# A change to a kernel

A Trainium2 kernel in Tile. Each change is traced through the code before it is run; then its result is given, and at the end why.

## The inputs

From the reference program:

~~~python
D_MODEL = 1024
BATCH = 1
SEQ = 1024
DEPTH = 1
CHUNK = 64
N_PAST_CHUNKS = 8
BAND = (N_PAST_CHUNKS + 1) * CHUNK
ATT_HEADS = 8
ATT_HEAD_DIM = 64
ATT_WIDTH = ATT_HEADS * ATT_HEAD_DIM
MAX_REL = 256
N_REL = 2 * MAX_REL + 1
DN_HEADS = 4
DN_HEAD_DIM = 128
DN_WIDTH = DN_HEADS * DN_HEAD_DIM
CONV_K = 4
D_FF = 4 * D_MODEL
EPS = 1e-6
SPLITS = [ATT_WIDTH, 2 * ATT_WIDTH, 3 * ATT_WIDTH,
          3 * ATT_WIDTH + 3 * DN_WIDTH,
          3 * ATT_WIDTH + 4 * DN_WIDTH,
          3 * ATT_WIDTH + 4 * DN_WIDTH + DN_HEADS]
IN_COLS = 3 * ATT_WIDTH + 4 * DN_WIDTH + 2 * DN_HEADS
kernel_name = "hymba_chunkattn_gdn_hybrid"
_drawn_inputs = setup_inputs
def setup_inputs(seed: int = 0) -> dict:
    key = jax.random.key(seed)
    ks = jax.random.split(key, 16)
    f32 = jnp.float32
    def nrm(k, shape, s):
        return jax.random.normal(k, shape, f32) * s
    x = nrm(ks[0], (BATCH, SEQ, D_MODEL), 1.0)
    mix_norm_gain = 1.0 + nrm(ks[1], (DEPTH, D_MODEL), 0.05)
    w_in = nrm(ks[2], (DEPTH, D_MODEL, IN_COLS), D_MODEL ** -0.5)
    att_q_gain = 1.0 + nrm(ks[3], (DEPTH, ATT_HEAD_DIM), 0.05)
    att_k_gain = 1.0 + nrm(ks[4], (DEPTH, ATT_HEAD_DIM), 0.05)
    rel_bias = nrm(ks[5], (DEPTH, ATT_HEADS, N_REL), 0.2)
    att_out_gain = 1.0 + nrm(ks[6], (DEPTH, ATT_WIDTH), 0.05)
    dn_conv_w = nrm(ks[7], (DEPTH, CONV_K, 3 * DN_WIDTH), CONV_K ** -0.5)
    dn_a_log = jnp.log(jax.random.uniform(ks[8], (DEPTH, DN_HEADS), f32, 1.0, 16.0))
    dt = jnp.exp(jax.random.uniform(ks[9], (DEPTH, DN_HEADS), f32,
                                    float(np.log(1e-3)), float(np.log(1e-1))))
    dn_dt_bias = dt + jnp.log(-jnp.expm1(-dt))
    dn_out_gain = 1.0 + nrm(ks[10], (DEPTH, DN_HEAD_DIM), 0.05)
    w_out = nrm(ks[11], (DEPTH, D_MODEL, D_MODEL), D_MODEL ** -0.5)
    ffn_norm_gain = 1.0 + nrm(ks[12], (DEPTH, D_MODEL), 0.05)
    w_ff1 = nrm(ks[13], (DEPTH, D_MODEL, D_FF), D_MODEL ** -0.5)
    w_ff2 = nrm(ks[14], (DEPTH, D_FF, D_MODEL), D_FF ** -0.5)
    return {"x": x, "mix_norm_gain": mix_norm_gain, "w_in": w_in,
            "att_q_gain": att_q_gain, "att_k_gain": att_k_gain, "rel_bias": rel_bias,
            "att_out_gain": att_out_gain, "dn_conv_w": dn_conv_w, "dn_a_log": dn_a_log,
            "dn_dt_bias": dn_dt_bias, "dn_out_gain": dn_out_gain, "w_out": w_out,
            "ffn_norm_gain": ffn_norm_gain, "w_ff1": w_ff1, "w_ff2": w_ff2}
def setup_inputs(seed=0):
    import zlib
    import numpy as np
    out = dict(_drawn_inputs(seed))
    spreads = {}
    factors = {'dn_out_gain': 2.783, 'att_k_gain': 2.688}
    for name, (base, spread) in spreads.items():
        noise = np.random.default_rng([zlib.crc32(name.encode()), seed]).standard_normal(out[name].shape)
        drawn = base * np.exp(spread * noise) if base else spread * noise
        out[name] = __import__('jax').numpy.asarray(drawn.astype(out[name].dtype))
    for name, factor in factors.items():
        out[name] = (out[name] * factor).astype(out[name].dtype)
    return out
~~~

## The kernel

This version passes the check below. Parts that the changes do not touch are left out, as marked.

~~~python
from contextlib import ExitStack
import concourse.bass as bass
import concourse.tile as tile
from concourse import bass_utils, mybir
from concourse.masks import make_identity
from concourse._compat import with_exitstack
F32 = mybir.dt.float32
F32R = mybir.dt.float32r
AF = mybir.ActivationFunctionType
ALU = mybir.AluOpType
AX = mybir.AxisListType
P = 128
SEQ = 1024
DM = 1024
NKT = DM // P
NT = SEQ // P
# ... lines 17 to 23 left out
DFF = 4 * DM
# ... lines 25 to 27 left out
AQ, AK, AV = 0, 512, 1024
DQ, DK, DV = 1536, 2048, 2560
# ... lines 30 to 47 stand in the diff
    tc: tile.TileContext,
    x: bass.AP,
# ... lines 50 to 65 left out
):
# ... lines 67 to 72 left out
    slots = {"x": 2, "jq": 2, "jv": 2, "jg": 2, "raw": 2, "cv": 5, "pp": 7, "dk": 8, "wr": 3, "on": 2, "wh": N_W,
             "u": 24, "wl": N_W}
    pools = {tag: mixer.enter_context(tc.tile_pool(name="pool_" + tag, bufs=n)) for tag, n in slots.items()}
    spool = mixer.enter_context(tc.tile_pool(name="spool", bufs=12))
    mpool = mixer.enter_context(tc.tile_pool(name="mpool", bufs=1))
    ps_a = mixer.enter_context(tc.tile_pool(name="ps_a", bufs=3, space=PS))
    ps_t = mixer.enter_context(tc.tile_pool(name="ps_t", bufs=2, space=PS))
    ps_o = mixer.enter_context(tc.tile_pool(name="ps_o", bufs=1, space=PS))
# ... lines 81 to 106 left out
    for t, pat, cm, base in ((tri_u, 1, -1, 0), (tri_s, -1, 1, -1)):
        nc.gpsimd.affine_select(
            out=t, in_=ones, pattern=[[pat, P]], compare_op=ALU.is_ge,
            fill=0.0, base=base, channel_multiplier=cm,
# ... lines 111 to 117 left out
    def rsqrt(st, ss, n, scale, eps, name, out=None):
# ... lines 119 to 124 left out
        r = small(st, name + "_r", n) if out is None else out
# ... lines 126 to 134 left out
    def split(src, hi, lo, hi_eng, lo_eng):
        a = nc.scalar.copy(hi, src) if hi_eng is nc.scalar else hi_eng.tensor_copy(hi, src)
        return a.ins, lo_eng.tensor_tensor(lo, src, hi.bitcast(F32), ALU.subtract).ins
    lo_turn = [0]
    def load_w(src, name, tags=("wh", "wl")):
        raw = page("wr", name + "_r")
        nc.sync.dma_start(out=raw, in_=src)
        hi = page(tags[0], name + "_h", F32R)
        lo = page(tags[1], name + "_l", F32R)
# ... lines 144 to 155 stand in the diff
    r_row, w_dk, squares = [None, None], [], [[None, None], [None, None]]
    u_low = [quarter(f"ul1_{i}", F32R) for i in range(2)]
    u = [[(page("u", f"uh{hf}_{k}", F32R), part(u_low[k // 4], k % 4) if hf else page("u", f"ul{hf}_{k}", F32R))
          for k in range(NKT)] for hf in range(2)]
    def load_xt(hf, k):
# ... lines 161 to 169 left out
        if not hf and not k:
            w_dk.append(load_w(w_in[0:P, DK:DK + 512], "wdk_0"))
        acc = squares[hf][k % 2]
        if acc is None:
            squares[hf][k % 2] = acc = page("pp", f"xs{hf}{k}")
            nc.scalar.activation(acc, raw, AF.Square)
        else:
            nc.scalar.activation(raw, raw, AF.Square)
            (nc.gpsimd if k % 2 else nc.vector).tensor_tensor(acc, acc, raw, ALU.add)
    for k in range(NKT):
        if k:
            w_dk.append(load_w(w_in[k * P:(k + 1) * P, DK:DK + 512], f"wdk_{k}"))
# ... lines 182 to 186 left out
    fgain = cpool.tile([P, NKT], F32, name="fgain")
    nc.sync.dma_start(out=fgain, in_=ffn_gain)
    gqk = mpool.tile([P, 3], F32, name="gqk")
    for i, src in enumerate((q_gain, k_gain)):
# ... lines 191 to 204 left out
    wab = mpool.tile([P, NKT, 8], F32, name="wab")
    nc.sync.dma_start(out=wab, in_=w_in[:, DAB:DAB + 8].rearrange("(k p) c -> p k c", p=P))
    wab2 = mpool.tile([P, NKT, 16], F32R, name="wab2")
    split(wab, wab2[:, :, 0:8], wab2[:, :, 8:16], nc.scalar, nc.vector)
    state = [mpool.tile([P, 4, P], F32, name=f"state{i}") for i in range(2)]
    q_dr = dram.tile([NT, 64, 2, 2, 512], F32, name="q_dr")
    k_dr = dram.tile([4, 2, P, SEQ], F32, name="k_dr")
    v_dr = dram.tile([NT, P, 512], F32, name="v_dr")
    dq_dr = dram.tile([NT, P, 4, P], F32, name="dq_dr")
    dv_dr = dram.tile([NT, P, 4, P], F32, name="dv_dr")
# ... lines 215 to 224 left out
        ps = bank(ps_t, f"{name}col{hf}")
# ... lines 226 to 230 left out
        ps = bank(ps_t, f"{name}row{hf}")
# ... lines 232 to 235 left out
    def interleave(*gens):
        done = [0.0] * len(gens)
        live = set(range(len(gens)))
# ... lines 239 to 248 left out
        ps = bank(ps_a, name)
# ... lines 250 to 253 left out
        ps = bank(ps_a, name)
# ... lines 255 to 264 left out
        ps = [bank(p, f"dk{hf}{ct}_ps") for ct, p in enumerate(pools)]
# ... lines 266 to 275 left out
        for hf in range(2):
# ... lines 277 to 309 left out
        for hf in range(2):
# ... lines 311 to 320 left out
        for hf in range(2):
# ... lines 322 to 327 left out
        ps = bank(ps_o, "abt")
# ... lines 329 to 361 left out
        return dict(beta=beta, edec=edec, br=br, br2=br2, nbr=nbr, ned=ned, gh=gh.bitcast(F32), gl=gl)
# ... lines 363 to 421 left out
    def decay(tag, n, ab, h4, msk, lhs, eng):
# ... lines 423 to 429 left out
        L = page(tag, n)
# ... lines 431 to 438 left out
    def delta_prep(kT, ab):
        for c in range(NT):
# ... lines 441 to 443 left out
            four_t(tp, head(kT[c]))
            ss = sumsq(page("pp", n + "_sq"), "p", tp, n)
            if c + 1 < NT:
                kt = page("pp", n + "_kt")
                nc.vector.tensor_tensor(b4(kt), b4(tp), bc_row(ab["edec"][:, 1, h4]), ALU.mult)
                nc.sync.dma_start(out=kt_dr[c], in_=kt)
            yield 500
            L = decay("pp", n + "_L", ab, h4, tri_s, tri_ur, nc.vector)
            r = rsqrt("p", ss, 4, 1.0, EPS, n)
            br, br2 = ab["br"][:, h4], ab["br2"][:, h4]
            nc.gpsimd.tensor_tensor(br, ab["beta"][:, h4], r, ALU.mult)
            nc.gpsimd.tensor_tensor(br2, br, r, ALU.mult)
            nc.gpsimd.tensor_tensor(ab["nbr"][:, h4], br2, ab["ned"][:, h4], ALU.mult)
            yield 500
            mp = bank(ps_d, n + "_m")
            four(mp, lambda h, hs: kT[c][:, hs], lambda h, hs: kT[c][:, hs])
            A = page("pp", n + "_A")
            for h in range(4):
                hs = slice(h * P, (h + 1) * P)
                nc.vector.scalar_tensor_tensor(
                    A[:, hs], mp[:, hs], ab["br2"][:, 4 * c + h:4 * c + h + 1], L[:, hs],
                    ALU.mult, ALU.mult)
            nc.sync.dma_start(out=a_dr[c], in_=A)
            yield 900
# ... lines 468 to 470 left out
        td = page("pp", "td")
        for c in range(NT):
# ... lines 473 to 479 left out
        yield 0
        for i in range(31):
# ... lines 482 to 488 left out
            yield 1000
        nc.vector.tensor_copy(ad, xd.rearrange("p r e -> p e r"))
# ... lines 491 to 496 stand in the diff
            for a in args[1:]:
                step(*a)
    def delta_low(b, W, tag):
        n = f"l{b}"
        W += [page("pp", f"{n}_w{i}") for i in range(2)]
        xa, s1 = page(tag, n + "_xa"), page(tag, n + "_s1")
        XA = xa.rearrange("p (c h e) -> p c h e", c=4, h=4)
        Y = [w.rearrange("p (c h e) -> p c h e", c=2, h=4) for w in W[-2:]]
        a4 = a_dr[4 * b:4 * b + 4].rearrange("c r (h e) -> c r h e", h=4)
        for i in range(2):
            nc.gpsimd.memset(W[-2 + i], 0.0)
        for c in range(4):
            q = 16 * b + 4 * c
            for k in range(4):
                nc.sync.dma_start(out=Y[c // 2][32 * k:32 * k + 32, c % 2, :, 32 * (k % 2):32 * (k % 2) + 32],
                                  in_=y_dr[q + k])
# ... lines 513 to 519 stand in the diff
            rs, rs2 = slice(r0, r0 + 32), slice(r0 + 32, r0 + 64)
# ... lines 521 to 527 stand in the diff
            held(places, lambda c, h, hs: nc.tensor.matmul(
                p2[rs, hs], XA[rs, c, h, :], s1[rs, hs], start=True, stop=True))
# ... lines 530 to 536 stand in the diff
        Y = b4(Yp)
        A = sa[:, 0:256].rearrange("p (h e) -> p h e", h=4)
        Yd = W[c // 2].rearrange("p (c h e) -> p c h e", c=2, h=4)[:, c % 2]
        nc.sync.dma_start(out=A[64:128], in_=a_dr[c].rearrange("r (h e) -> r h e", h=4)[64:128, :, 0:64])
# ... lines 541 to 547 stand in the diff
        for h in range(4):
# ... lines 549 to 555 stand in the diff
            nc.tensor.matmul(p4[0:64, hs], sa[0:64, hs], sa[0:64, 256 + h * 64:320 + h * 64],
# ... lines 557 to 563 stand in the diff
        h4 = slice(4 * c, 4 * c + 4)
        kT = kTs[c]
        S, S2 = state[c % 2], state[(c + 1) % 2]
        dq, dv, dg = (page(k, f"{n}_{k}") for k in ("jq", "jv", "jg"))
        for t, src in ((dq, dq_dr), (dv, dv_dr), (dg, dg_dr)):
            nc.sync.dma_start(out=b4(t), in_=src[c])
# ... lines 570 to 581 stand in the diff
                hs = slice(h * P, (h + 1) * P)
# ... lines 583 to 602 stand in the diff
                for h in range(4):
                    nc.vector.scalar_tensor_tensor(
                        S2[:, h, :], S[:, h, :], ab["edec"][:, 2, 4 * c + h:4 * c + h + 1],
# ... lines 606 to 622 stand in the diff
        qs = small("c", n + "_qs", 4)
# ... lines 624 to 635 stand in the diff
            nc.vector.tensor_tensor(o, o, po, ALU.add)
        else:
            nc.vector.tensor_copy(o, po)
        ss = sumsq(po, "c", o, n)
        nc.gpsimd.tensor_tensor(ss, ss, q2, ALU.mult)
        f = rsqrt("c", ss, 4, 1.0 / P, EPS, n)
# ... lines 642 to 677 stand in the diff
            return b
        def load_new(g):
            for i in range(2):
                b = bias_page("u" if g else "on", f"biasn{g}{i}")
# ... lines 682 to 685 left out
                new[g].append(b)
        def load_old(g):
            for i in range(4):
# ... lines 689 to 691 left out
                old[g].append(b)
        def load_keys(g, hf):
            for i in range(4):
# ... lines 695 to 698 left out
                keys[g][hf].append(k)
        def load_values(ts):
            for t in ts:
                tl = page("dk" if t < 2 else "wl", f"vt{t}")
                nc.gpsimd.tensor_copy(tl[:, 0:1], after[:, 0:1])
                nc.sync.dma_start(out=tl, in_=v_dr[t])
                vt.append(tl)
        def load_rest():
# ... lines 707 to 709 left out
            load_values(range(4, NT))
            load_keys(1, 0)
            load_keys(1, 1)
        keys, old, new, vt = [[[], []], [[], []]], [[], []], [[], []], []
# ... lines 714 to 716 left out
        tiles, outs = {}, {}
        def start(g, t):
            n = f"t{g}{t}"
            T = dict(n=n, k0=max(0, t - 4))
            T["kb"] = max(0, t - 1)
            if (g, t) == (1, 1):
                T["q"] = [page("on", f"{n}_q{m}", F32R) for m in range(2)]
                for r0 in (0, 64):
                    for m in range(2):
                        nc.sync.dma_start(out=T["q"][m].bitcast(F32)[r0:r0 + 64], in_=q_dr[t, :, m, g, :])
            else:
# ... lines 728 to 730 left out
                    nc.sync.dma_start(out=qf[r0:r0 + 64].rearrange("p (m c) -> p m c", m=2), in_=q_dr[t, :, :, g, :])
# ... lines 732 to 738 stand in the diff
            cost = 0
            for hf in range(2):
                a, b = max(ka, 4 * hf), min(kb, 4 * hf + 4)
                if a >= b:
                    continue
                k = keys[g][hf][i]
# ... lines 745 to 748 left out
                cost += max(214, (b - a) * 107)
            return cost
        def score(g, t, pp):
            T = tiles[g, t]
# ... lines 753 to 758 stand in the diff
                i = 2 * pp + e
                c = slice(e * 256 + 256 - wb, e * 256 + 256)
# ... lines 761 to 766 stand in the diff
                    i = 2 * pp + e
                    bk = bank(ps_a, f"{n}_sa{i}")
                    cost += product(g, T, i, bk, 0, k0, kb)
# ... lines 770 to 791 stand in the diff
                for j in range(nb):
                    c = e * 256 + 256 - (nb - j) * P
                    nc.tensor.transpose(tp[:, c:c + P], sb[:, c:c + P], ident)
# ... lines 795 to 804 stand in the diff
                        nc.tensor.transpose(tp[:, js], sa[e][:, js], ident)
# ... lines 806 to 814 stand in the diff
            na, nb = kb - k0, t + 1 - kb
            if pp == 0:
                T["po"] = bank(ps_o, n + "_o")
            po = T["po"]
            ta, tb = T["p"].pop(pp)
            for j in range(na + nb):
                for e in range(2):
                    h = 4 * g + 2 * pp + e
                    c = j * P if j < na else e * 256 + 256 - (na + nb - j) * P
                    nc.tensor.matmul(po[64 * e:64 * e + 64, pp * P:(pp + 1) * P], vt[k0 + j][:, 64 * h:64 * h + 64],
                                     (ta[e] if j < na else tb)[:, c:c + P], start=(j == 0), stop=(j == na + nb - 1))
        def finish(g, t):
            T = tiles.pop((g, t))
            n, sums, po = (T[k] for k in ("n", "sums", "po"))
            tot = small("t", n + "_tot", 4)
            if T["kb"] > T["k0"]:
# ... lines 831 to 834 left out
            if not g:
                if t % TPH == 0:
                    on = quarter(n + "_on")
                    outs.update((t + i, part(on, i)) for i in range(TPH))
            o = outs[t]
            ot = T["spare"][:, 0:256]
            nc.scalar.copy(ot, po[:, 0:256])
            po = bank(ps_t, n + "_on")
            for pp in range(2):
                nc.tensor.transpose(po[:, pp * P:(pp + 1) * P], ot[:, pp * P:(pp + 1) * P], ident)
# ... lines 845 to 853 left out
        def turn(t):
            o = outs.pop(t)
# ... lines 856 to 860 left out
                                    bc_row(again), ALU.mult)
# ... lines 862 to 905 stand in the diff
                    if (g, t) == (0, 2):
                        load_rest()
                    if (g, t) == (0, 6):
# ... lines 909 to 931 stand in the diff
            w.append([None] * NKT)
            for k in order:
                w[j][k] = load_w(w_out[k * P:(k + 1) * P, j * 512:(j + 1) * 512], f"wo{j}_{k}",
                                 (("wh", "u"), ("u", "wl"))[j])
        def mixed(hf):
            parts.append([None] * NKT)
            low = [quarter(f"ml1{b}", F32R) for b in range(2)] if hf else None
            for j, k in enumerate(order):
                src = part(mix[hf][k // 4], k % 4)
                hi = page("u" if hf else ("pp", "cv")[k // 4], f"mh{hf}{k}", F32R)
                lo = part(low[k // 4], k % 4) if hf else page("dk", f"ml{hf}{k}", F32R)
# ... lines 943 to 947 left out
                parts[hf][k] = hi, lo
        def rows(j, hf, acc):
            R[j, hf] = r = quarter(f"h{j}{hf}")
            for i in range(4):
                n = f"op{j}{hf}{i}"
                s = slice(i * P, (i + 1) * P)
# ... lines 954 to 960 stand in the diff
                    begun.append(nc.scalar.activation(acc, part(r, i), AF.Square).ins)
                else:
                    sq = page("wh", n + "_q")
                    nc.scalar.activation(sq, part(r, i), AF.Square)
                    nc.gpsimd.tensor_tensor(acc, acc, sq, ALU.add)
            nc.sync.dma_start(out=h_dr[j, hf], in_=q4(r))
            for i in range(4):
                nc.scalar.mul(part(r, i), part(r, i), fgain[:, 4 * j + i:4 * j + i + 1])
# ... lines 969 to 983 stand in the diff
        return t.rearrange("p (k c) -> p k c", k=2)
    def ff1(R, started, psw, pools):
# ... lines 986 to 988 left out
        begun, held = {}, []
# ... lines 990 to 992 left out
        def parts(src, name, key):
# ... lines 994 to 997 left out
            begun.setdefault(key, split(src, hi, lo, nc.scalar, nc.vector))
            return hi, lo
        def uop(key):
            if key in B:
                return B[key]
            a, b, src = {"b11": (None, None, "b11"), "b21": (None, None, "b21"), "t1": ("b12", "b11", "b11"),
                         "t2": ("b22", "b11", "b11"), "b22": (None, None, "b22"), "t3": ("b22", "b12", "b12"),
                         "t4": ("b11", "b21", "b21")}[key]
            B[key] = []
            for i in range(2):
                t = wide(R[src], i)
                if a:
                    nc.vector.tensor_tensor(t, wide(R[a], i), wide(R[b], i), ALU.subtract)
                hi = page2("u" + key, f"{key}h{i}", F32R)
                lo = page2("u" + key, f"{key}l{i}", F32R)
                split(t, hi, lo, nc.scalar, nc.vector)
                B[key] += [(part(hi, k), part(lo, k)) for k in range(2)]
            return B[key]
        def norm_col():
            acc = page2("ut4", "acc")
            nc.sync.dma_start(out=acc, in_=sq_dr)
            ps = psw.tile([P, 1024], F32, tag="bk", name="hcol")
            for q in range(NT):
                nc.tensor.matmul(ps[:, q:q + 1], acc[:, q * P:(q + 1) * P], ones[:, 0:1], start=True, stop=True)
            with tc.issue_after(held[-1][2]):
                m = nc.vector.tensor_scalar(r_col, ps[:, 0:NT], 1.0 / DM, EPS, ALU.mult, ALU.add)
                with tc.issue_after(m.ins):
                    nc.vector.reciprocal(r_col, r_col)
        def norm_row():
            ps = psw.tile([P, 1024], F32, tag="bk", name="hrow")
            for q in range(NT):
# ... lines 1029 to 1031 left out
        def block(sb):
            def lw(tag, name, kh, c):
                t = page2(tag, f"{name}_{sb}")
# ... lines 1035 to 1038 left out
            first = "w" if sb else "w0"
            a11 = lw(first, "wa11", 0, 0)
            a12 = lw(first, "wa12", 1, 0)
# ... lines 1042 to 1115 left out
        first = [block(sb) for sb in range(2)]
# ... lines 1117 to 1120 left out
        for _ in range(2):
            next(first[0])
        norm_row()
        for emit, z, _ in held:
# ... lines 1125 to 1128 left out
    def ff2(psw, pools):
        NK = 4
# ... lines 1131 to 1139 left out
        def product(name, prep, by_rows=False):
# ... lines 1141 to 1143 left out
            def step(i, k, q):
# ... lines 1145 to 1150 left out
            for i in range(2):
                ab = []
# ... lines 1153 to 1168 left out
        def store(x, j, hf, eng=nc.sync):
# ... lines 1170 to 1172 left out
        nb = DFF // (2 * NK * P)
        for kb in range(nb):
            last = kb == nb - 1
# ... lines 1176 to 1187 left out
            a11, b11 = wq("r", "a11", k1, 0), fq("r", "b11", k1, 0)
            a21, a22, b12 = wq("rc", "a21", k1, 1), wq("rc", "a22", k2, 1), fq("rc", "b12", k1, 1)
            a12, b21 = wq("r2", "a12", k2, 0), fq("r2", "b21", k2, 0)
            b22 = fq("r2", "b22", k2, 1)
# ... lines 1192 to 1207 left out
            def merge(eng, i, z):
# ... lines 1209 to 1227 left out
            def prep4(i):
                tt(b21[i], b11[i], b21[i], ALU.subtract)
                return a22[i], b21[i]
            accumulate(1, product(f"p1{kb}", lambda i: (a11[i], b11[i])))
            accumulate(5, product(f"p5{kb}", prep5))
            accumulate(2, product(f"p2{kb}", lambda i: (a12[i], b21[i])))
            if last:
                merge(nc.gpsimd, 2, 1)
# ... lines 1236 to 1238 left out
            if last:
                merge(nc.vector, 6, 1)
                merge(nc.gpsimd, 3, 5)
                for m in range(2):
                    nc.gpsimd.tensor_tensor(y[5][m], y[5][m], h11[m], ALU.add)
                merge(nc.vector, 3, 6)
                store(y[3], 0, 1)
            accumulate(7, product(f"p7{kb}", prep7))
            if last:
                merge(nc.vector, 7, 6)
                merge(nc.vector, 4, 7)
                merge(nc.gpsimd, 5, 7)
                store(y[5], 1, 1, nc.scalar)
            ps = product(f"p4{kb}", prep4, last)
            if not last:
                accumulate(4, ps, ALU.subtract)
                continue
# ... lines 1256 to 1259 left out
    def ffn(R, begun):
        with ExitStack() as st:
            psw = st.enter_context(tc.tile_pool(name="psw", bufs=4, space=PS, reuse_waits="tile"))
            def stage(st, name, sizes):
                made = {}
                for tag, n in sizes.items():
                    p = st.enter_context(tc.tile_pool(name=f"{name}_{tag}", bufs=n, reuse_waits="tile"))
                    made[tag] = p, n
                return made
            with ExitStack() as st1:
                ff1(R, begun, psw, stage(st1, "ff1", {"w0": 2, "h": 2, "l": 2, "ub11": 4, "ub21": 4, "ut1": 4, "ut2": 4,
                                               "ub22": 4, "ut3": 4, "ut4": 4, "w": 6, "h2": 1, "l2": 1, "r2": 1}))
            ff2(psw, stage(st, "ff2", {"s1": 2, "hB": 4, "r": 8, "hA": 4, "lA": 4, "rc": 6, "r2": 8, "lB": 4, "y7": 2}))
    def first_steps(gen, n):
        for _ in range(n):
            yield next(gen)
    def chained(*gens):
        for g in gens:
            yield from g
    kT = []
    first = [first_proj(0, (ps_a, ps_a, ps_a, ps_o))]
    r_row[0] = page("on", "rr0")
    row_scales(squares[0], 0, "r", r_col[:, 0:4], r_row[0])
    for k in range(NKT):
        load_xt(1, k)
    first.append(first_proj(1, (ps_d, ps_d, ps_t)))
    r_row[1] = page("on", "rr1")
    row_scales(squares[1], 1, "r", r_col[:, 4:8], r_row[1])
# ... lines 1288 to 1305 stand in the diff
_OUTS = [((1, 1024, 1024), "float32")]
def _layout(name, a):
# ... lines 1308 to 1310 left out
    if name == "x_t":
        return a[0].T.reshape(NKT, P, SEQ)
# ... lines 1313 to 1317 left out
    if name in ("mix_norm_gain", "ffn_norm_gain"):
        return a[0].reshape(NKT, P).T
    if name == "att_out_gain":
        return a[0].reshape(4, P).T
# ... lines 1322 to 1324 left out
def kernel(**inputs):
# ... lines 1326 to 1328 left out
    from concourse import mybir as _mybir
    from concourse.bass_utils import run_bass_kernel_spmd as _run
    nc = _bacc.Bacc("TRN2", target_bir_lowering=False, num_devices=1, dynamic_dma_scratch_size=1024)
    arrays, args = {}, []
    for name in _INS:
        a = _np.ascontiguousarray(_layout(name, _np.asarray(inputs["x" if name == "x_t" else name])))
        arrays[f"in_{name}_dram"] = a
        args.append(nc.dram_tensor(f"in_{name}_dram", a.shape, _mybir.dt.from_np(a.dtype), kind="ExternalInput").ap())
    for i, (shape, dtype) in enumerate(_OUTS):
        dt = _mybir.dt.from_np(_np.dtype(dtype))
        args.append(nc.dram_tensor(f"out_{i}_dram", shape, dt, kind="ExternalOutput").ap())
    with _tile.TileContext(nc, schedule_with_timeline_sim=True) as tc:
        hymba_kernel(tc, *args)
# ... lines 1342 to 1344 left out
~~~

## The check

Each version is built for the chip and then run in the instruction-level simulator with its race detector on. The run must end, and the outputs must be finite and agree with the reference within bounds. A version can fail by a data race, a semaphore race, a deadlock, NaN or inf, wrong values, a read of memory that it has not written, or a refusal by the build. The simulator fills memory that was never written with NaN and refuses most reads of bytes that still belong to an earlier tile. Tile gives a tile its slot at its first write; tiles of one tag take their slots in the order in which the code first writes them, while other ready work may be reordered; a deadlock over slots is found when the kernel is built. The race detector takes semaphore waits and drains, with what follows from them, as order. Queue order serves between TensorE's matmuls and transposes, except in the row-tile case below; on another engine it does not order a compute instruction's write after an earlier compute instruction's read, whatever the distance. It also counts as data races, when nothing orders them, two engines on one PSUM bank and 32-partition quadrant, reads included; two matmuls from different row tiles of one tiling mode into one bank and quadrant; and two Pool instructions in which different Q7 cores both read or both write the same 16 partitions, the cores being counted from each operand's start partition. A wait on an engine's compute instruction covers its earlier compute instructions. Most reads of SBUF or PSUM bytes last written under another tensor's name are refused, padding included.

## Change 1, to the kernel above

~~~diff
--- before.py
+++ after.py
@@ -30,18 +30,47 @@
 DG, DAB = 3072, 3584
 WIN = 640
 N_W = 10
-ORDER = "OSMOSMFSOMOSMSL"
 LATE = 2
 SPREAD = 5
 WARM = 11
 LAST = {"b22": "t1", "t3": "t2", "t4": "b22"}
 RS = "a"
-DELTA = 69e3
+DELTA = 71e3
 AHEAD = 3
-LS, LT, LD = 5000, 2000, 300
-LAGS = 0.05
+LATENCY, MARGIN = 250, 400
+LEAD = 0.06
+START = 5000
+PLAN = []
 NV = 6
-WV = 2.5
+class Clock:
+    def __init__(self):
+        self.now, self.idle = 0, 0
+        self.free = dict(v=[], s=[], g=[])
+        self.banks = dict(a=[0] * 3, t=[0] * 2, o=[0], d=[0] * 2)
+        self.when = {}
+    def reset(self):
+        self.now = 0
+        self.free.update(v=[], s=[], g=[])
+        for b in self.banks.values():
+            b[:] = [0] * len(b)
+        self.when.clear()
+    def pe(self, cost):
+        self.now += cost
+        return self.now + LATENCY
+    def on(self, engine, cost, *after):
+        t = max((self.now,) + after)
+        busy = self.free[engine] = [b for b in self.free[engine] if b[1] > self.now]
+        for a, b in busy:
+            if t + cost <= a:
+                break
+            t = max(t, b)
+        busy.append((t, t + cost))
+        busy.sort()
+        return t + cost + 100
+    def give(self, pool, t):
+        self.banks[pool].pop(0)
+        self.banks[pool].append(t)
+        return t + MARGIN
 @with_exitstack
 def hymba_kernel(
     ctx: ExitStack,
@@ -144,12 +173,12 @@
         lo_turn[0] += 1
         split(raw, hi, lo, nc.scalar, nc.gpsimd if lo_turn[0] % 2 else nc.vector)
         return hi, lo
-    def mm3(ps, terms):
+    def mm3(ps, terms, first=True, last=True):
         n = 3 * len(terms)
         i = 0
         for (ah, al), (bh, bl) in terms:
             for a, b in ((ah, bh), (ah, bl), (al, bh)):
-                nc.tensor.matmul(ps, a, b, start=(i == 0), stop=(i == n - 1))
+                nc.tensor.matmul(ps, a, b, start=(first and i == 0), stop=(last and i == n - 1))
                 i += 1
     mgain = cpool.tile([P, NKT], F32, name="mgain")
     r_col = cpool.tile([P, NT], F32, name="r_col")
@@ -491,6 +520,8 @@
         for dst, src in ((x_dr, xd), (y_dr, ad)):
             for h in range(4):
                 nc.sync.dma_start(out=dst[:, :, h, :], in_=src.rearrange("(q h) r e -> h q r e", h=4)[h])
+    clock = Clock()
+    pe, on, give, when = clock.pe, clock.on, clock.give, clock.when
     def held(args, step):
         first = step(*args[0])
         with tc.issue_after(first.ins), tc.high_priority():
@@ -513,7 +544,7 @@
             for r0 in (0, 64):
                 nc.sync.dma_start(out=XA[r0:r0 + 32, c], in_=x_dr[q + r0 // 32])
                 nc.sync.dma_start(out=XA[r0 + 32:r0 + 64, c], in_=a4[c, r0 + 32:r0 + 64, :, r0:r0 + 32])
-        yield 0
+        yield clock.now + 8000, "d"
         places = [(c, h, slice(128 * c + 32 * h, 128 * c + 32 * h + 32)) for c in (3, 2, 1, 0) for h in range(4)]
         p1 = bank(ps_d, n + "_p1")
         for r0 in (0, 64):
@@ -521,7 +552,8 @@
             held(places, lambda c, h, hs: nc.tensor.matmul(
                 p1[rs, hs], XA[rs2, c, h, :], Y[c // 2][rs2, c % 2, h, 32:64], start=True, stop=True))
             nc.scalar.copy(s1[rs], p1[rs])
-        yield 1000
+            t = on("s", 260, pe(1100))
+        yield give("d", t), "d"
         p2 = bank(ps_d, n + "_p2")
         for r0 in (0, 64):
             rs = slice(r0, r0 + 32)
@@ -530,7 +562,8 @@
             for i in range(2):
                 nc.scalar.mul(Y[i][rs, :, :, 32:64],
                               p2[rs, 256 * i:256 * i + 256].rearrange("p (c h e) -> p c h e", c=2, h=4), -1.0)
-        yield 1000
+            t = on("s", 530, pe(1100))
+        when["low", b] = give("d", t)
     def delta_merge(c, W, res):
         n = f"m{c}"
         Yp, sa = page("pp", n + "_yb"), page("pp", n + "_sa")
@@ -541,7 +574,8 @@
         nc.gpsimd.memset(Y[64:128, :, 0:64], 0.0)
         nc.gpsimd.tensor_copy(Y[0:64, :, 0:64], Yd[0:64])
         nc.gpsimd.tensor_copy(Y[64:128, :, 64:128], Yd[64:128])
-        yield 0
+        on("g", 1700)
+        yield max(clock.now + 5000, when.get(("low", c // 4), 0)), "d"
         tp = bank(ps_d, n + "_tp")
         for h in range(4):
             nc.tensor.transpose(tp[0:64, h * 64:h * 64 + 64], Yd[0:64, h, :], ident[0:64, 0:64])
@@ -549,7 +583,7 @@
             nc.tensor.matmul(tp[0:64, 256 + h * 64:320 + h * 64], A[64:128, h, :], Yd[64:128, h, :],
                              start=True, stop=True)
         nc.scalar.copy(sa[0:64, :], tp[0:64, :])
-        yield 700
+        yield give("d", on("s", 577, pe(900))), "d"
         p4 = bank(ps_d, n + "_p4")
         for h in range(4):
             hs = slice(h * 64, h * 64 + 64)
@@ -557,7 +591,7 @@
                              start=True, stop=True)
         nc.scalar.mul(Y[0:64, :, 64:128], p4[0:64, 0:256].rearrange("p (h e) -> p h e", h=4), -1.0)
         res[c] = Yp
-        yield 400
+        when["Y", c] = give("d", on("s", 375, pe(600)))
     def delta_state(c, ab, kTs, Ys, D):
         n = f"c{c}"
         T = "wh" if c + 1 < NT else "jv"
@@ -570,12 +604,14 @@
         if c + 1 < NT:
             ktail = page("cv", n + "_kt")
             nc.sync.dma_start(out=ktail, in_=kt_dr[c])
+        yield clock.now + 2000, "d"
         tp = bank(ps_d, n + "_tpv")
         four_t(tp, head(dv))
         rr = dv
         nc.vector.tensor_tensor(b4(rr), b4(tp), bc_row(ab["br"][:, h4]), ALU.mult)
-        yield 500
+        t = give("d", on("v", 690, pe(440)))
         if c:
+            yield max(t, when["state"]), "d"
             pk = bank(ps_d, n + "_pk")
             four(pk, lambda h, hs: kT[:, hs], lambda h, hs: S[:, h, :])
             for h in range(4):
@@ -583,20 +619,23 @@
                 nc.vector.scalar_tensor_tensor(
                     rr[:, hs], pk[:, hs], ab["nbr"][:, 4 * c + h:4 * c + h + 1], rr[:, hs],
                     ALU.mult, ALU.add)
-            yield 900
+            t = give("d", on("v", 1380, pe(900)))
+        yield max(t, when["Y", c]), "d"
         pvn = bank(ps_d, n + "_pv")
         Y = Ys.pop(c)
         four(pvn, lambda h, hs: Y[:, hs], lambda h, hs: rr[:, hs])
         vn = page(T, n + "_vn")
         nc.scalar.copy(vn, pvn)
-        yield 900
+        t = give("d", on("s", 582, pe(900)))
         o = page("cv", n + "_o")
         if c:
+            yield 0, "d"
             pq = bank(ps_d, n + "_pq")
             four(pq, lambda h, hs: dq[:, hs], lambda h, hs: S[:, h, :])
             nc.vector.tensor_tensor(b4(o), b4(pq), bc_row(ab["edec"][:, 0, h4]), ALU.mult)
-            yield 900
+            when["o", c] = give("d", on("v", 686, pe(900)))
         if c + 1 < NT:
+            yield t, "d"
             pS = bank(ps_d, n + "_pS")
             four(pS, lambda h, hs: ktail[:, hs], lambda h, hs: vn[:, hs])
             if c:
@@ -606,17 +645,20 @@
                         pS[:, h * P:(h + 1) * P], ALU.mult, ALU.add)
             else:
                 nc.vector.tensor_copy(S2, b4(pS))
+            when["state"] = give("d", on("v", 1380, pe(900)))
         D[c] = dq, dg, vn, o
-        yield 900
     def delta_out(c, ab, kTs, D):
         n = f"c{c}"
         T = "wh" if c + 1 < NT else "cv"
         h4 = slice(4 * c, 4 * c + 4)
         kT = kTs[c]
         dq, dg, vn, o = D.pop(c)
+        yield 0, "d"
+        on("g", 2130)
         Lt = decay(T, n + "_Lt", ab, h4, tri_u, tri_sr, nc.gpsimd)
         nc.gpsimd.tensor_tensor(b4(Lt), b4(Lt), bc_mask(tri_u), ALU.mult)
-        yield 450
+        Lt_at = on("g", 1330, give("d", on("s", 597, pe(570))))
+        yield 0, "d"
         tp = bank(ps_d, n + "_tpq")
         four_t(tp, head(dq))
         nq = rsqrt("c", sumsq(tp, "c", tp, n + "q"), 4, 1.0, EPS, n + "q")
@@ -624,12 +666,14 @@
         nc.gpsimd.tensor_scalar(qs, nq, P ** -0.5, None, ALU.mult)
         q2 = small("c", n + "_q2", 4)
         nc.gpsimd.tensor_tensor(q2, qs, qs, ALU.mult)
-        yield 500
+        give("d", on("v", 690, on("s", 582, pe(440))))
+        on("g", 2500)
+        yield Lt_at, "d"
         mp = bank(ps_d, n + "_mt")
         four(mp, lambda h, hs: kT[:, hs], lambda h, hs: dq[:, hs])
         att = page(T, n + "_att")
         nc.vector.tensor_tensor(att, mp, Lt, ALU.mult)
-        yield 900
+        yield give("d", on("v", 688, pe(900))), "d"
         po = bank(ps_d, n + "_po")
         four(po, lambda h, hs: att[:, hs], lambda h, hs: vn[:, hs])
         if c:
@@ -642,36 +686,36 @@
         nc.gpsimd.tensor_tensor(f, f, qs, ALU.mult)
         nc.vector.tensor_tensor(b4(o), b4(o), bc_row(f), ALU.mult)
         D[c] = o, dg
-        yield 900
+        t = give("d", on("v", 690, on("s", 601, on("v", 687, pe(900)))))
+        when["of", c] = on("v", 821, on("g", 3200, t)) + MARGIN
     def delta_fin(c, D):
         n = f"c{c}"
         o, dg = D.pop(c)
+        yield when["of", c], "d"
         tp = bank(ps_d, n + "_tpo")
         four_t(tp, head(o))
         if c % TPH == 0:
             mix[c // TPH][1] = quarter(f"mixd{c // TPH}")
         nc.vector.scalar_tensor_tensor(q4(mix[c // TPH][1])[:, :, (c % TPH) * P:(c % TPH + 1) * P], b4(tp), dng,
                                        b4(dg), ALU.mult, ALU.mult)
-        yield 500
+        give("d", on("v", 746, pe(440)))
     def delta_all(ab, kTs, W):
         Ys, D = {}, {}
-        yield from delta_merge(0, W, Ys)
-        merge = delta_merge(1, W, Ys)
+        yield dict(M=chained(delta_merge(0, W, Ys), delta_merge(1, W, Ys)))
         for c in range(NT + LATE):
-            gens = dict(S=delta_state(c, ab, kTs, Ys, D) if c < NT else iter(()),
-                        O=delta_out(c - 1, ab, kTs, D) if 0 < c <= NT else iter(()),
-                        F=delta_fin(c - LATE, D) if c >= LATE else iter(()), M=merge)
-            merge = delta_merge(c + 2, W, Ys) if c + 2 < NT else iter(())
-            if c == 2:
-                merge = chained(delta_low(1, W, "wh"), merge)
-            gens["L"] = merge
-            for k in ORDER:
-                cost = next(gens[k], None)
-                if cost is not None:
-                    yield cost
-            for k in "SOFM":
-                yield from gens[k]
-    def attention(after, delta, values):
+            gens = {}
+            if c < NT:
+                gens["S"] = delta_state(c, ab, kTs, Ys, D)
+            if 0 < c <= NT:
+                gens["O"] = delta_out(c - 1, ab, kTs, D)
+            if c + 2 < NT:
+                gens["M"] = delta_merge(c + 2, W, Ys)
+                if c == 2:
+                    gens["M"] = chained(delta_low(1, W, "wh"), gens["M"])
+            if c >= LATE:
+                gens["F"] = delta_fin(c - LATE, D)
+            yield gens
+    def attention(after, delta, values, outputs):
         def bias_page(tag, name):
             b = page(tag, name)
             nc.gpsimd.tensor_copy(b[:, 0:1], after[:, 0:1])
@@ -732,7 +776,7 @@
                 T["q"] = [part(q, m) for m in range(2)]
             T["sums"] = small("t", n + "_sum", 8)
             T["nm"] = small("t", n + "_nm", 8)
-            T["s"], T["p"] = {}, {}
+            T["s"], T["p"], T["done"] = {}, {}, {}
             tiles[g, t] = T
         def product(g, T, i, bk, off, ka, kb):
             q = T["q"]
@@ -753,6 +797,7 @@
             n, k0, kb, nm = (T[k] for k in ("n", "k0", "kb", "nm"))
             wa, wb = (kb - k0) * P, (t + 1 - kb) * P
             cost = 0
+            done = T["done"][pp] = []
             bk = bank(ps_a, f"{n}_sb{pp}")
             sb = page("u" if g or t > 1 else "wr", f"{n}_pb{pp}")
             for e in range(2):
@@ -761,6 +806,8 @@
                 cost += product(g, T, i, bk, c.start, kb, t + 1)
                 nc.vector.tensor_tensor_reduce(sb[:, c], bk[:, c], new[g][pp][:, c], -1.0, 3.0e38,
                                                ALU.add, ALU.min, nm[:, 4 + i:5 + i])
+                done.append(on("v", 180 + wb * 1.25, pe(30 + wb * 0.9)))
+            give("a", done[1])
             sa = [None, None]
             if wa:
                 for e in range(2):
@@ -770,22 +817,27 @@
                     sa[e] = page("u", f"{n}_pa{i}")
                     nc.vector.tensor_tensor_reduce(sa[e][:, 0:wa], bk[:, 0:wa], old[g][i][:, 384 - wa:384], -1.0,
                                                    nm[:, 4 + i:5 + i], ALU.add, ALU.min, nm[:, i:i + 1])
+                    done[e] = on("v", 305 + wa * 1.04, pe(max(234, wa * 0.92)))
+                    give("a", done[e])
             for e in range(2):
                 i = 2 * pp + e
                 c = slice(e * 256 + 256 - wb, e * 256 + 256)
                 m = nm[:, i:i + 1] if wa else nm[:, 4 + i:5 + i]
                 nc.scalar.activation(sb[:, c], sb[:, c], AF.Exp, bias=m, scale=-1.0,
                                      accum_out=T["sums"][:, 4 + i:5 + i])
+                done[e] = on("s", 480 + wb * 0.85, done[e])
                 if wa:
                     nc.scalar.activation(sa[e][:, 0:wa], sa[e][:, 0:wa], AF.Exp, bias=m, scale=-1.0,
                                          accum_out=T["sums"][:, i:i + 1])
+                    done[e] = on("s", 480 + wa * 0.83, done[e])
             T["s"][pp] = sa, sb
-            return cost
         def flip(g, t, pp):
             T = tiles[g, t]
             n, k0, kb = (T[k] for k in ("n", "k0", "kb"))
             na, nb = kb - k0, t + 1 - kb
             sa, sb = T["s"].pop(pp)
+            done = T["done"][pp]
+            yield done[1] + MARGIN, "t"
             T["spare"] = sb
             tp = bank(ps_t, f"{n}_tpb{pp}")
             for e in range(2):
@@ -795,10 +847,12 @@
             tb = page("raw", f"{n}_tb{pp}", w=516)
             w3 = [t_[:, 0:512].rearrange("p (a b) -> p a b", a=2)[:, :, 256 - nb * P:256] for t_ in (tb, tp)]
             nc.scalar.copy(*w3)
+            t = give("t", on("s", 140 + nb * 220, pe(nb * 218)))
             ta = [None, None]
             if na:
                 for e in range(2):
                     i = 2 * pp + e
+                    yield 0, "t"
                     tp = bank(ps_t, f"{n}_tpa{i}")
                     for j in range(na):
                         js = slice(j * P, (j + 1) * P)
@@ -806,9 +860,12 @@
                     ta[e] = page("u", f"{n}_ta{i}")
                     if e:
                         turned[1].append(nc.vector.tensor_copy(ta[e][:, 0:na * P], tp[:, 0:na * P]).ins)
+                        t = max(t, give("t", on("v", 155 + na * 132, pe(na * 109))))
                     else:
                         turned[0].append(nc.scalar.copy(ta[e][:, 0:na * P], tp[:, 0:na * P]).ins)
+                        t = max(t, give("t", on("s", 155 + na * 107, pe(na * 109))))
             T["p"][pp] = ta, tb
+            ready.append(t)
         def multiply(g, t, pp):
             T = tiles[g, t]
             n, k0, kb = (T[k] for k in ("n", "k0", "kb"))
@@ -862,44 +919,99 @@
             return 500
         units = [(g, t, pp) for g in range(2) for t in range(NT) for pp in range(2)]
         size = [min(t + 1, 5) for g, t, pp in units]
-        total = sum(664 * n + 390 for n in size)
-        now, spent, deltas, begun, flipped, multiplied = 0, 0, 0, 0, 0, 0
-        ends, ready, later = [], [], []
-        delta_at, live = 0, {"d", "v"}
-        def fill(gen, name):
-            cost = next(gen, None)
-            if cost is None:
-                live.discard(name)
-            return cost or 0
-        while multiplied < len(units) or later or live:
-            later.sort(key=lambda p: p[0])
-            first = begun < len(units) and begun - multiplied < AHEAD and ("v" not in live or units[begun][1] < 2)
-            wants = "d" in live and now >= delta_at
-            if wants and deltas < DELTA * (spent / total - LAGS):
-                cost = fill(delta, "d")
-                now, deltas = now + cost, deltas + cost
-                delta_at = now + LD
-            elif multiplied < flipped and now >= ready[multiplied]:
-                g, t, pp = units[multiplied]
-                multiply(g, t, pp)
-                now += 218 * size[multiplied] + 240
-                spent += 218 * size[multiplied] + 240
-                if pp:
-                    later.append((now + 1200, 220, finish, (g, t)))
-                multiplied += 1
-            elif later and now >= later[0][0]:
-                _, cost, step, args = later.pop(0)
+        total, spent, deltas, begun, multiplied = sum(size), 0, 0, 0, 0
+        ready, later, live = [], [], {}
+        banks = clock.banks
+        groups = delta
+        fed = next(groups)
+        def live_add(name, gen):
+            first = next(gen, None)
+            if first is not None:
+                live[name] = gen, first
+        for k, gen in fed.items():
+            live_add(k, gen)
+        flipped = 0
+        flipping = None
+        values_left, outputs_gen, fill = True, None, 0
+        def at(want):
+            t, pool = want
+            return max(t, banks[pool][0]) if pool else t
+        while True:
+            if not any(k in live for k in "MSOF") and fed is not None:
+                fed = next(groups, None)
+                for k, gen in (fed or {}).items():
+                    live_add(k, gen)
+                continue
+            todo = []
+            lag = deltas < DELTA * (spent / total + LEAD)
+            for r, k in enumerate("SMOF"):
+                if k in live:
+                    todo.append((at(live[k][1]), (0 if lag else 6) + 0.1 * r, k))
+            if multiplied < len(ready):
+                t = max(ready[multiplied:multiplied + 2])
+                if multiplied + 2 <= len(ready):
+                    todo.append((max(t, banks["o"][0]), 1, "multiply"))
+            for p in later[:1]:
+                todo.append((max(p[0], banks["t"][0]), 2, "later"))
+            if flipping is None and flipped < begun and flipped - multiplied < 2:
+                flipping = flip(*units[flipped])
+                flipping = flipping, next(flipping)
+            if flipping is not None:
+                todo.append((at(flipping[1]), 3, "flip"))
+            if begun < len(units) and begun - multiplied < AHEAD + 1 and (begun - flipped < AHEAD - 1):
+                a = banks["a"]
+                todo.append((max(a[0], a[1] - 500, a[2] - 900, START if not begun else 0), 4, "score"))
+            if values_left:
+                todo.append((banks["a"][0], 7, "values"))
+            elif flipped == len(units) and not any(p[1] is finish and p[2][1] < NT - 1 for p in later):
+                if outputs_gen is None:
+                    outputs_gen = outputs()
+                if fill < 30 and (multiplied < len(units) or later or live):
+                    todo.append((banks["a"][0], 8, "outputs"))
+            if not todo or (len(todo) == 1 and todo[0][2] == "outputs"):
+                break
+            best = min(todo, key=lambda p: (max(p[0] - clock.now, 0), p[1]))
+            if best[0] > clock.now:
+                clock.idle += best[0] - clock.now
+                PLAN.append((round(clock.now / 1e3, 1), round((best[0] - clock.now) / 1e3, 2), best[2]))
+                clock.now = best[0]
+            k = best[2]
+            PLAN.append((round(clock.now / 1e3, 1), k, 'u', begun, flipped, multiplied))
+            if k in live:
+                gen = live[k][0]
+                before = clock.now
+                want = next(gen, None)
+                deltas += clock.now - before
+                if want is None:
+                    del live[k]
+                else:
+                    live[k] = gen, want
+            elif k == "multiply":
+                for n in units[multiplied:multiplied + 2]:
+                    multiply(*n)
+                    pe(218 * size[multiplied])
+                pe(300)
+                spent += 2 * size[multiplied]
+                t = give("o", on("s", 366, clock.now + LATENCY))
+                later.append((t, finish, units[multiplied][0:2]))
+                multiplied += 2
+            elif k == "later":
+                _, step, args = later.pop(0)
                 step(*args)
-                now += cost
-                if step is finish and args[0]:
-                    later.append((now + 8000, 440, turn, args[1:]))
-            elif flipped < begun and now >= ends[flipped] and flipped - multiplied < 2:
-                flip(*units[flipped])
-                now += 218 * size[flipped]
-                spent += 218 * size[flipped]
-                ready.append(now + LT)
-                flipped += 1
-            elif first:
+                if step is finish:
+                    t = give("t", on("v", 420, pe(220)))
+                    if args[0]:
+                        t = on("v", 853, on("g", 3200, on("s", 780, t)))
+                        later.append((t + MARGIN, turn, args[1:]))
+                        later.sort(key=lambda p: p[0])
+                else:
+                    give("t", on("v", 682, pe(440)))
+            elif k == "flip":
+                want = next(flipping[0], None)
+                flipping = want and (flipping[0], want)
+                if want is None:
+                    flipped += 1
+            elif k == "score":
                 g, t, pp = units[begun]
                 if pp == 0:
                     start(g, t)
@@ -909,23 +1021,19 @@
                         load_new(1)
                         load_old(1)
                 score(g, t, pp)
-                now += 228 * size[begun] + 150
-                spent += 228 * size[begun] + 150
-                ends.append(now + LS)
                 begun += 1
-            elif "v" in live:
-                now += fill(values, "v")
-            elif wants:
-                cost = fill(delta, "d")
-                now, deltas = now + cost, deltas + cost
-                delta_at = now + LD
+            elif k == "values":
+                if next(values, None) is None:
+                    values_left = False
+                else:
+                    give("a", on("s", 690, pe(5500)))
             else:
-                at = [p[0] for p in later[:1]] + ready[multiplied:multiplied + 1] + ends[flipped:flipped + 1]
-                if "d" in live:
-                    at.append(delta_at)
-                at = min(a for a in at if a > now)
-                now = at
-    def out_proj():
+                next(outputs_gen)
+                pe(690)
+                fill += 1
+        PLAN.append((round(clock.now / 1e3, 1), round(clock.idle / 1e3, 1), round(deltas / 1e3, 1)))
+        return outputs_gen or outputs()
+    def out_proj(result):
         order = (4, 5, 6, 7, 0, 1, 2, 3)
         w, parts, R, begun = [], [], {}, []
         def weights(j):
@@ -954,7 +1062,9 @@
                 xt = page("wr", n + "_x")
                 nc.sync.dma_start(out=xt, in_=x_t[4 * j + i, :, hf * TH:(hf + 1) * TH])
                 ps = bank(ps_a, n)
-                mm3(ps, [((w[j][k][0][:, s], w[j][k][1][:, s]), parts[hf][k]) for k in order])
+                for m, k in enumerate(order):
+                    mm3(ps, [((w[j][k][0][:, s], w[j][k][1][:, s]), parts[hf][k])], m == 0, m == NKT - 1)
+                    yield
                 nc.vector.tensor_tensor(part(r, i), ps, xt, ALU.add)
                 if i == 0 and acc is None:
                     acc = page("on", n + "_q")
@@ -969,15 +1079,15 @@
             return acc
         weights(0)
         mixed(0)
-        acc = rows(0, 0, None)
+        acc = yield from rows(0, 0, None)
         weights(1)
-        acc = rows(1, 0, acc)
+        acc = yield from rows(1, 0, acc)
         nc.sync.dma_start(out=sq_dr[:, 0:TH], in_=acc)
         mixed(1)
-        acc = rows(1, 1, None)
-        acc = rows(0, 1, acc)
+        acc = yield from rows(1, 1, None)
+        acc = yield from rows(0, 1, acc)
         nc.sync.dma_start(out=sq_dr[:, TH:SEQ], in_=acc)
-        return dict(b11=R[0, 0], b21=R[1, 0], b12=R[0, 1], b22=R[1, 1]), begun[0]
+        result.update(R=dict(b11=R[0, 0], b21=R[1, 0], b12=R[0, 1], b22=R[1, 1]), begun=begun[0])
     def wide(t, i):
         return t[:, i * 1024:(i + 1) * 1024]
     def two(t):
@@ -1288,18 +1398,20 @@
     for _ in delta_proj(u, DK, 4, "dk", None, kT, w_dk, first):
         pass
     ab = ab_proj(u)
-    W = []
+    W, result = [], {}
     after = []
     values = att_proj(u, AV, "v", after)
     interleave(
         (chained(delta_proj(u, DQ, 0, "dq", dq_dr), delta_proj(u, DV, 8, "dv", dv_dr), gate_proj(u),
                  att_proj(u, AK, "k"), att_proj(u, AQ, "q"), first_steps(values, NV)), 1.0),
-        (chained(delta_prep(kT, ab), delta_low(0, W, "pp")), 0.35))
+        (chained(delta_prep(kT, ab), (1000 for _ in delta_low(0, W, "pp"))), 0.35))
+    clock.reset()
     with tc.manual_schedule(engines={mybir.EngineType.PE}):
-        attention(after[NV - 1], delta_all(ab, kT, W), values)
-    R, begun = out_proj()
+        rest = attention(after[NV - 1], delta_all(ab, kT, W), values, lambda: out_proj(result))
+    for _ in rest or ():
+        pass
     mixer.close()
-    ffn(R, begun)
+    ffn(result["R"], result["begun"])
 _INS = ["x", "x_t", "mix_norm_gain", "w_in", "att_q_gain", "att_k_gain", "rel_bias", "att_out_gain",
         "dn_conv_w", "dn_a_log", "dn_dt_bias", "dn_out_gain", "w_out", "ffn_norm_gain",
         "w_ff1", "w_ff2"]
~~~

### Trace

1. The hunks in order.
   - Constants: `ORDER`, `LS`, `LT`, `LD`, `LAGS` and `WV` go. `Clock` arrives, a build-time model with bank lists a=3, t=2, o=1, d=2.
   - `mm3` gains `first` and `last`, which drive the start/stop flags of one PSUM bank.
   - `delta_low`, `delta_merge`, `delta_state`, `delta_out`, `delta_fin`: the yields become (time, pool) pairs; the device instructions stay. Tags pp, wh, jq, jv, jg, cv, besides small tiles and quarters, and pool `ps_d`.
   - `delta_all`: yields groups of generators. The merge for chunk c+2 moves into group c, and `delta_low(1)` into group 2.
   - `score`, `flip`, `multiply`: `flip` becomes a generator, and multiplies run in pairs.
   - The main loop is a new picker. It may also run `outputs()`, which is `out_proj`, inside the manual PE order.
   - `out_proj` becomes a generator with one yield per k. It uses tags wh, u, wl, wr, pp, cv, dk, on, quarters and pool `ps_a`.
   - The tail drains `rest` and reads `result`.

2. Keys of `when`. Does `yield max(t, when["Y", c])` ever meet a missing key? The first group runs merges 0 and 1, and group c runs merge c+2. A new group is fetched only when `not any(k in live for k in "MSOF")`. `when["Y", c]` is therefore set before group c, for c=0, 4 and 7 alike. `when["state"]` is set by S of c-1. `when["of", c]` is set by O in group c+1 and read by F in group c+2. `D.pop(c)` follows the same order. This closes.

3. pp slots (7) with the earlier merge. Group 0: W0, W1, Y0, Y1, Y2, sa2 = 6. Group 1: W0, W1, Y1, Y2, Y3, sa3 = 6. Group 2: W2, W3, Y2, Y3, Y4, sa4 = 6, because merge 3 was the last reader of W0 and W1. Later groups hold no more than this, so it fits.

4. PSUM flags. `mm3(ps, [...], m == 0, m == NKT - 1)` gives start only at m=0, i=0 and stop only at m=7, i=2. Other work runs between the yields, but `ps` owns its whole bank of `ps_a`, and two live tiles never share a bank. The Trainium skill's PSUM page says a first matmul clears bits only over its own bank and the quadrants written. No other group's start reaches this one, so this closes.

5. Paired multiplies. `raw` has two slots, one `tb` per flipped unit. `flipped - multiplied < 2` with pairs lets two flips run before a multiply, which uses exactly two slots. `T["po"]` is made at pp=0 and both halves follow at once. `T["spare"]` is the sb of pp=1, whose transposes precede `finish`. This closes.

6. Data read by early outputs. `mixed(0)` reads `mix[0]`, chunks 0 to 3. Outputs need `flipped == 32` and no pending finish below t=7. A flip of unit 31 needs multiplied=30. `turn(3)` and `delta_fin(3)` lie groups earlier in the pacing, so no early read shows.

7. Slots taken by early outputs. The first `next(outputs_gen)` emits `weights(0)` (8 pages of wh, 8 of u), all of `mixed(0)`, and the k=4 step. In `mixed(0)`, `("pp", "cv")[k // 4]` puts k=4..7 in cv, so four of cv's five slots. They are read again by `rows(1, 0, acc)`, so they free only after 64 steps, while `fill < 30` stops at 30 inside the loop. Are they compatible with the live delta? For chunk 7, `o` is in cv, and `T = "wh" if c + 1 < NT else "cv"` puts Lt and att in cv as well. That makes o7 + Lt7 + att7 + 4 = 7 > 5.
   - Started after att7 is past its reader, o7 + 4 = 5 fits.
   - Started between Lt7 and att7, the holders are o7, Lt7, o6, mh04, mh05. mh06 can take o6's slot after F6, but mh07 waits for Lt7 or o7. att7 is first written after mh07, so it waits behind it. Lt7 frees only after `tensor_tensor(att, mp, Lt, ...)`, and o7 only after F7. That is a cycle.

8. Can the picker start outputs in that window? The only guards are on `flipped`, `later` and `fill`. The condition `(multiplied < len(units) or later or live)` allows a live delta. The pacing has to answer.
   - Delta PE cost per chunk: S 4040, O 2810, F 440, M 1500, so 8 × 8790 = 70320. Less 1800 (c=0 lacks pk and pq) and 900 (c=7 lacks pS), plus 4400 for low, gives 72020.
   - Groups 8 and 9 (O7, F6, F7) cost 3690, so group 7 ends at 68330. Group 7 costs 6390 and starts near 61940.
   - Threshold with multiplied=28: 71000 × (100/120 + 0.06) = 63.4k. With multiplied=30: 71000 × (110/120 + 0.06) = 69.3k.
   - At the multiply that brings 30, delta therefore stands near 63.4k, plus what idle gaps added at priority 6. That is inside group 7.

9. After that multiply, flips 30 and 31 cost about 1090 of PE each, with bank waits, so roughly 6 to 8 µs with delta work between. The rest of group 7 costs about 4.9k, and its chain pk, pv, pq takes above 5 µs. Both end at about the same time, and outputs become eligible around the start of group 8.

10. Group 8. O7 issues Lt (570) at once and tpq (440), then `yield Lt_at, "d"`. `Lt_at` passes 570+250+597+100+400 and a gpsimd step of 1330+100 behind `on("g", 2130)` and O6's 3200. That is about 4 µs or more. Ready PE work in that time is Lt and tpq, about 1.0k, the last multiply pair, about 2.5k, and one finish, 220. F6 waits for `when["of", 6]`. Once those run out, the earliest entry is `(banks["a"][0], 8, "outputs")`, since scores ended long before. Priority 8 matters only against equally ready work, so outputs start exactly between Lt7 and att7.

11. Would an earlier start avoid it? In group 7, Lt6, att6 and vn6 are in wh. Three plus eight weights exceed `N_W = 10`, so that start is at risk too. Only a delta about 2k to 6k ahead of its threshold escapes. Step 8 gives a little extra from gaps, and an exact value would need the whole picker run by hand.

12. Remaining place: u (24) may hold more score pages, as up to four units are begun. The keys and bias tags are left out, so no total can be formed. The tail `for _ in rest or ()` completes `result` before `ffn`, so it closes.

13. Weighing. Flags, keys, pp and pairing close. The open place is `mixed(0)` taking four cv slots while chunk 7 of the delta still needs cv, in a PE order that is fixed. The hand timing puts the first fill in that window, though it is an estimate and the constants look fitted to a measured plan. The forecast is a slot cycle found at build.

Verdict before the run: it deadlocks (chance of passing: 45 in 100).

### Result

The version deadlocked.

~~~text
DeadlockException: Deadlock detected!
Tile mh06_6602 (needed by I-6604, InstTensorCopy from kernel.py::165) is waiting for a slot of tag 'cv' of pool 'pool_cv' (bufs=5); all of that tag's slots are held by c6_o_6062, c7_Lt_6496, c7_o_6426, mh04_6594, mh05_6598.
Tile op003_x_6815 (needed by I-6816, InstDMACopy from kernel.py::1063) is waiting for a slot of tag 'wr' of pool 'pool_wr' (bufs=3); all of that tag's slots are held by op000_x_6627, op001_x_6740, op002_x_6777.
If the tiles on a line above must be live at the same time, raise bufs= for their tag or give some of them another tag.
  line 1452, in kernel: with _tile.TileContext(nc, schedule_with_timeline_sim=True) as tc:
~~~

## Trying a fix

Trace steps 7 and 10 found it: mh06_6602 waits in cv (bufs=5) behind c6_o, c7_Lt, c7_o, mh04 and mh05, because `outputs` started inside group 8. The op003_x wait in wr follows from it. The picker's guard lacks cv's remaining delta users.

~~~diff
--- before.py
+++ after.py
@@ -967,5 +967,5 @@
                 if outputs_gen is None:
                     outputs_gen = outputs()
-                if fill < 30 and (multiplied < len(units) or later or live):
+                if not set("SMO") & set(fed or ()) and fill < 30 and (multiplied < len(units) or later or live):
                     todo.append((banks["a"][0], 8, "outputs"))
             if not todo or (len(todo) == 1 and todo[0][2] == "outputs"):
~~~

With the guard, outputs can start only in group 9 or after the groups end, so the transposes and matmuls that free c6_o, c7_Lt and att7 stand earlier in the PE order. Then c7_o plus mh04 to mh07 make exactly 5 in cv. Left-out slot counts, for `quarter` and u above all, remain a risk: h00 may wait for a page that a later `turn` frees. The shown message gives no sign of that. Chance of passing: 77 in 100.

The patched version passed the check.

The run confirms the simulator result only; the patched version was not run on a chip. The guard cures the fault: `fed` must hold only F or be finished, so the PE instructions of O7 and F6 are emitted before `mixed(0)` and the output matmuls. It gives up filling until group 8 has ended but still allows `outputs` beside group 9. The forecast's worry over `quarter`, `u` and h00 rested on left-out lines, and the run met no deadlock over them.

## Why change 1 failed

Tiles of one tag are first written in code order, and inside `manual_schedule` PE follows emission order, so a slot freed only through a later PE instruction cannot serve an earlier one. Before the change `R, begun = out_proj()` stood after `attention` and outside that block, with the whole delta emitted ahead of every output page. The change's guard waits for `flipped` and `later`, not for the delta: a delta in `live` only permits the fill.

On a chip. The build stops while the instructions are being ordered, so no program exists and nothing reaches a chip.

The trace in hindsight. The forecast was right. Step 10 decided it: outputs start "between Lt7 and att7", with F6 waiting; the holders bear this out, though its times were estimates.

Step 7: "free only after 64 steps" is false. The last reads of k=4..7 come at steps 57 to 60. Its "mh06 can take o6's slot after F6" did not happen: `c6_o` was still held and `mh06` itself blocked.

Step 3: "W0, W1, Y0, Y1, Y2, sa2 = 6" is false. Merge 1 is W0's last reader, so groups 0 and 1 hold 5.

Step 8: "The only guards are on `flipped`, `later` and `fill`" is false. The test is an `elif` after `if values_left`, so `values` must be finished too; that does not hold back the start in group 8.

Step 11's range of "2k to 6k" was a guess. Its `wh` overflow (3 + 8 > 10) is barred in the patched version, since group 7 contains S and O.

To carry over. When a later phase is let into a hand-fixed PE order, count its pages in every shared tag beside the earlier phase's unfinished pages at each point where the guard permits a start, not where the pacing model is hoped to put it. A shortage deadlocks only where the release of the slot itself waits, directly or not, on the page that wants it, for instance through the PE order or the tag's own order.
